# A change to a kernel

A Trainium2 kernel in Tile. Each change is traced through the code before it is run; then its result is given, and at the end why.

## The inputs

From the reference program:

~~~python
D_MODEL = 1024
BATCH = 1
SEQ = 256
DEPTH = 2
GRID_W = 64
CTX_LEN = 256
HEAD_DIM = 64
ROPE_BASE = 10000.0
EPS = 1e-6
NEG_INF = -1e30
Q_BLOCK = 128
MLA_HEADS = 8
MLA_NOPE = 64
MLA_ROPE = 32
MLA_V = 64
MLA_Q_RANK = 256
MLA_KV_RANK = 128
MLA_IN = MLA_Q_RANK + MLA_KV_RANK + MLA_ROPE
NA_HEADS = 8
NA_KR_MAX = 8
NA_KC = 16
NA_CB = 16
NA_KB = 2 * NA_KC
SWA_HEADS = 16
SWA_KV_HEADS = 2
SWA_WINDOW = 128
SWA_BLOCK = 128
D_FF = (-(-8 * D_MODEL // 3) + 255) // 256 * 256
EVEN_IN = MLA_IN + 3 * NA_HEADS * HEAD_DIM
EVEN_OUT = MLA_HEADS * MLA_V + NA_HEADS * HEAD_DIM
ODD_IN = (SWA_HEADS + 2 * SWA_KV_HEADS) * HEAD_DIM
ODD_OUT = SWA_HEADS * HEAD_DIM
N_EVEN = (DEPTH + 1) // 2
N_ODD = DEPTH // 2
GROUP_WIDTH = D_MODEL // 4
N_GROUPS = 5
MIX_WIDTH = N_GROUPS * GROUP_WIDTH
POOL_WINDOWS = (2, 4, 8, 16)
POOL_CH = GROUP_WIDTH // len(POOL_WINDOWS)
CONV_WIDTH = 31
SHORT_CONV_WIDTH = 3
DIFF_HEADS = 4
DIFF_HEAD_DIM = GROUP_WIDTH // (2 * DIFF_HEADS)
MEM_HEADS = 4
def setup_inputs(seed=0):
    out = dict(first_inputs(seed))
    for name, value in second_inputs(seed + 1).items():
        if name != "x":
            out[name + "_2"] = value
    return out
def setup_inputs(seed=0):
    import zlib
    import numpy as np
    out = dict(_drawn_inputs(seed))
    spreads = {}
    factors = {'mla_q_norm': 8.0,
     'mla_kv_norm': 8.0,
     'na_rel_bias': 8.0,
     'swa_sinks': 8.0,
     'conv_ln_g_2': 5.105,
     'conv_ln_b_2': 5.705,
     'diff_qk_norm_2': 6.627,
     'diff_subln_2': 6.081,
     'mem_norm_2': 4.293,
     'mem_qk_norm_2': 3.991,
     'group_norm_2': 2.784,
     'norm_ffn_2': 7.885}
    for name, (base, spread) in spreads.items():
        noise = np.random.default_rng([zlib.crc32(name.encode()), seed]).standard_normal(out[name].shape)
        drawn = base * np.exp(spread * noise) if base else spread * noise
        out[name] = jnp.asarray(drawn.astype(out[name].dtype))
    for name, factor in factors.items():
        out[name] = (out[name] * factor).astype(out[name].dtype)
    return out
~~~

## The kernel

This version passes the check below. Parts that the changes do not touch are left out, as marked.

~~~python
import math
from contextlib import ExitStack
import numpy as np
import concourse.bacc as _bacc
import concourse.bass as bass
import concourse.tile as tile
from concourse import mybir
from concourse.bass_utils import run_bass_kernel_spmd
FT = mybir.dt.float32
FR = mybir.dt.float32r
F16 = mybir.dt.float16
BF = mybir.dt.bfloat16
I32 = mybir.dt.int32
U32 = mybir.dt.uint32
AF = mybir.ActivationFunctionType
OP = mybir.AluOpType
AX = mybir.AxisListType
EPS = 1e-6
BIG = 1e30
DEPTH = 2
DFF = 2816
NFB = DFF // 128
WCH = 1024
POOL_WIN = (2, 4, 8, 16)
CONV_W = 31
CAND = [(a, b) for a in range(16) for b in range(16) if (a + 1) * (b + 1) <= 16]
# ... lines 27 to 37 stand in the diff
MIDK = 10
MQ, MN, MA = 1, 0, 3
NA = 64
GCH = (0, 64, 128)
# ... lines 42 to 44 left out
class Builder:
    def __init__(self, tc, i, out, stop=None):
        self.tc, self.nc, self.i, self.out, self.stop = tc, tc.nc, i, out, stop
        self.nlo = 0
        self.lo_pat = "gv"
    def pool(self, name, bufs=1, **kw):
        return self.tc.tile_pool(name=name, bufs=bufs, **kw)
    def stream(self, src, w=WCH):
        nc = self.nc
        raw = self.wp.tile([128, WCH], FT, name="raw", bufs=3)
        nc.sync.dma_start(raw[:, :w], src)
        hi = self.wp.tile([128, WCH], FR, name="hi", bufs=4)
# ... lines 57 to 62 left out
    def bank(self, tag, dt=FT):
        return self.pp.tile([128, 512], dt, name=tag, tag=tag, bufs=self.psb[tag])
    def mm3(self, out, wh, wl, xh, xl, start, stop):
        mm = self.nc.tensor.matmul
        mm(out, wh, xh, start=start, stop=False)
        mm(out, wh, xl, start=False, stop=False)
        mm(out, wl, xh, start=False, stop=stop)
    def lin(self, src, nblk, xh, xl, xs, T, evac, kc=8, tag="A", m=128, lead=1, first=False, last=0, mid=None, hooks=()):
# ... lines 71 to 102 left out
    def rstd(self, sets, T=256):
        return self.rs2(self.rs1(sets, T))
    def rs1(self, sets, T=256, pre=True):
        nc, V, sp = self.nc, self.nc.vector, self.sp
        nt = T // 128
# ... lines 108 to 112 left out
        for chunks, mat in sets:
            g = mat.shape[-1]
            offs.append((o, g))
            acc = None
            for j, a in enumerate(chunks):
# ... lines 118 to 121 left out
                if pre:
                    acc = sq
                if not pre or j == len(chunks) - 1:
                    for t in range(nt):
                        nc.tensor.matmul(cs[:, t * n + o:t * n + o + g], sq[:, t * 128:t * 128 + 128], mat,
# ... lines 127 to 129 left out
        N = nt * n
        v, y, t_ = self.tiny()
        yf = y.bitcast(FT)[:, :N]
        with self.tc.high_priority(offset=HPO):
            V.tensor_scalar(v[:, :N], cs[:, :N], EPS, None, op0=OP.add)
# ... lines 135 to 141 stand in the diff
        yf = y.bitcast(FT)
        V.tensor_scalar(y, v.bitcast(I32), 1, None, op0=OP.logical_shift_right)
        V.tensor_scalar(y, y, -1, 0x5F3759DF, op0=OP.mult, op1=OP.add)
        V.tensor_scalar(v, v, -0.5, None, op0=OP.mult)
        for _ in range(3):
            V.tensor_tensor(out=t_, in0=yf, in1=yf, op=OP.mult)
            V.tensor_tensor(out=t_, in0=t_, in1=v, op=OP.mult)
            V.scalar_tensor_tensor(yf, t_, 1.5, yf, op0=OP.add, op1=OP.mult)
    def sums_final(self, X, g1):
        nc, V, sp = self.nc, self.nc.vector, self.sp
        cs = self.bank("C")
        acc = [None, None]
        for k in range(8):
            for j in range(2):
# ... lines 156 to 159 left out
                else:
                    acc[j] = sp.tile([128, 256], FT, name="fm", bufs=2)
                    V.tensor_copy(acc[j], sq)
        for j in range(2):
            for t in range(2):
                nc.tensor.matmul(cs[:, 2 * j + t:2 * j + t + 1], acc[j][:, t * 128:t * 128 + 128], self.c1024,
# ... lines 166 to 168 left out
        with self.tc.high_priority(offset=HPO):
            V.tensor_scalar(v[:, 0:4], cs[:, 0:4], EPS, None, op0=OP.add)
            self.newton(y[:, 0:2], v[:, 0:2], t_[:, 0:2])
            V.tensor_tensor(out=t_[:, 2:4], in0=yf[:, 0:2], in1=yf[:, 0:2], op=OP.mult)
            V.tensor_tensor(out=v[:, 2:4], in0=cs[:, 2:4], in1=t_[:, 2:4], op=OP.mult)
            V.tensor_scalar(v[:, 2:4], v[:, 2:4], EPS, None, op0=OP.add)
# ... lines 175 to 180 stand in the diff
        for k in range(8):
            nc.scalar.activation(uh[:, k], X[:, k], AF.Copy, scale=gain[:, k:k + 1])
            V.scalar_tensor_tensor(ul[:, k], X[:, k], gain[:, k:k + 1], uh[:, k].bitcast(FT),
                                   op0=OP.mult, op1=OP.subtract)
        box = []
        def h1():
            box.append(self.sums(X) if final is None else self.sums_final(X, final))
        def h2():
            box[:] = self.rs2(box[0])
            r = self.sp.tile([128, 256], FT, name="rr", bufs=1)
            nc.scalar.copy(r, box[0])
            box.append(r)
# ... lines 193 to 204 stand in the diff
    def rs2(self, st):
        nc, V, sp = self.nc, self.nc.vector, self.sp
        yf, offs, n, nt = st
        T = nt * 128
        res = []
        bank, used = None, 512
        for o, g in offs:
            if used + T > 512:
                bank, used = self.bank("B"), 0
            for t in range(nt):
                c = t * n + o
                if g == 1:
                    st = yf[:, c:c + 1].to_broadcast([128, 128])
                else:
                    R = sp.tile([128, 128], FT, name="rs_R", bufs=1)
                    V.tensor_copy(R.rearrange("p (g k) -> p g k", g=g),
                                  yf[:, c:c + g, None].to_broadcast([128, g, 128 // g]))
                    st = R
                nc.tensor.matmul(bank[:, used + t * 128:used + t * 128 + 128], st, self.ident, start=True, stop=True)
            res.append(bank[:, used:used + T])
            used += T
        return res
    def split(self, hi, lo, src, he="s", le="v"):
        nc = self.nc
        if he == "s":
            nc.scalar.copy(hi, src)
        else:
            nc.vector.tensor_copy(hi, src)
        e = nc.vector if le == "v" else nc.gpsimd
        e.tensor_tensor(out=lo, in0=src, in1=hi.bitcast(FT), op=OP.subtract)
    def sums(self, X):
        return self.rs1([([X[:, k] for k in range(8)], self.c1024)])
    def norm_mod(self, H, l, b0, xh, xl, vs=None, st=None):
        nc, M = self.nc, self.M
        for v in vs or range(len(H)):
            X = H[v]
            r, = self.rs2(self.sums(X) if st is None else st)
            st = None
            s = slice(v * 256, v * 256 + 256)
            for k in range(8):
                t = self.sp.tile([128, self.SW], FT, name="nt", bufs=3)[:, :256]
# ... lines 246 to 249 left out
    def norm_gain(self, X, gain, xh, xl, T=256, keep=None):
        nc = self.nc
        X = X if isinstance(X, list) else [X[:, k] for k in range(8)]
# ... lines 253 to 255 left out
                t = self.sp.tile([128, self.SW], FT, name="nt", bufs=3)[:, :T]
# ... lines 257 to 273 left out
            X = self.cp.tile([128, 8, 256], FT, name="X")
# ... lines 275 to 302 left out
        self.ident, self.ones256 = self.mats[:, 0:128], self.mats[:, 128:256]
        self.c1024, self.c256, self.c128 = (self.mats[:, j:j + 1] for j in (256, 257, 258))
        self.c64, self.c32 = self.mats[:, 259:261], self.mats[:, 261:265]
        self.M = cp.tile([128, 2, 48, 2], FT, name="M")
    def col(self, name, n=1):
        o = PPO[name]
        return self.PP[:, o:o + n]
# ... lines 310 to 314 left out
    def mods(self, l, n, hooks=()):
        nc = self.nc
        ps = self.bank("B")
        for c in range(4):
            raw = self.wp.tile([128, WCH], FT, name="raw", bufs=3)
# ... lines 320 to 337 left out
            raw = self.wp.tile([128, WCH], FT, name="raw", bufs=3)
# ... lines 339 to 353 left out
        for _ in range(n):
            if self.todo:
                self.mod_cols(*self.todo.pop(0))
    def attend(self, S, nk, scale, V, o, sink=None):
        nc, sp, ap = self.nc, self.sp, self.atp
        st = sp.tile([128, 10], FT, name="st", bufs=4)
# ... lines 360 to 377 left out
        pts = ap.tile([128, 4, 256], FT, name="pts", bufs=2)
# ... lines 379 to 390 left out
        hh = fp.tile([128, NFB, T], FR, name="hh")
        hl = fp.tile([128, NFB, T], FR, name="hl")
        gate = {}
        def evac(n, ps):
            if n % 2 == 0:
                s = self.sp.tile([128, self.SW], FT, name="nt", bufs=3)
                nc.scalar.activation(s[:, :T], ps[:, :T], AF.Silu)
                gate[0] = s
            else:
                f = n // 2
                h = self.sp.tile([128, self.SW], FT, name="nt", bufs=3)
                nc.vector.tensor_tensor(out=h[:, :T], in0=gate[0][:, :T], in1=ps[:, :T], op=OP.mult)
                self.split(hh[:, f], hl[:, f], h[:, :T], he="v")
        return hh, hl, evac
    def swiglu_down(self, l, H, T, hh, hl, mid=None):
# ... lines 406 to 432 left out
    def first(self, X):
        nc, i, tc = self.nc, self.i, self.tc
        with ExitStack() as ctx:
            hp = ctx.enter_context(self.pool("hres"))
            C = hp.tile([128, 8, 256], FT, name="HC")
            H = [X, C]
# ... lines 439 to 447 left out
                xh = fp.tile([128, 8, 512], FR, name="xh")
                xl = fp.tile([128, 8, 512], FR, name="xl")
# ... lines 450 to 464 left out
            self.mkT = kv.tile([128, 2, 256], FT, name="mkT")
            self.mv = kv.tile([128, 2, 256], FT, name="mv")
# ... lines 467 to 469 left out
            self.mh = mp.tile([128, 8, 256], FR, name="mh")
# ... lines 471 to 477 left out
                xh = fp.tile([128, 8, 256], FR, name="xh")
                xl = fp.tile([128, 8, 256], FR, name="xl")
# ... lines 480 to 484 left out
    def start(self, H, xr, xh, xl):
        nc, i, M = self.nc, self.i, self.M
        V = nc.vector
        src = (i["x0"], i["c0"])
# ... lines 489 to 512 left out
        self.lo_pat = "gv"
    def att0(self, H, hp):
        nc, i, tc = self.nc, self.i, self.tc
        with self.pool("att0") as ap:
            self.atp = ap
            xh = ap.tile([128, 8, 512], FR, name="xh")
            xl = ap.tile([128, 8, 512], FR, name="xl")
            nqk = ap.tile([128, 8, 512], FT, name="nqk")
            self.start(H, nqk, xh, xl)
            mq = ap.tile([96, 8, 512], FT, name="mq")
            mk = ap.tile([96, 8, 512], FT, name="mk")
            mv = ap.tile([128, 4, 512], FT, name="mv")
# ... lines 525 to 533 left out
                def ev_q(n, ps):
                    nc.scalar.copy(pq[:, n], ps)
# ... lines 536 to 556 left out
                        t = self.sp.tile([128, self.SW], FT, name="nt", bufs=3)[:, :256]
# ... lines 558 to 610 left out
            with self.pool("att0b") as bp:
                self.atp = bp
                oh = ap.tile([128, 8, 512], FR, name="xh")
                ol = ap.tile([128, 8, 512], FR, name="xl")
# ... lines 615 to 618 left out
                for blk in range(8):
                    for cs, part in ((0, "l"), (256, "c")):
                        po = self.bank("B")
                        for hh in range(2):
                            if blk < 4:
# ... lines 624 to 626 left out
                                V = mv
                            else:
# ... lines 629 to 632 left out
                                V = nv
# ... lines 634 to 636 left out
                                bias = bp.tile([128, 2, 256], FT, name="bias", bufs=2)
# ... lines 638 to 661 left out
                M = self.M
# ... lines 663 to 672 left out
    def att1(self, H, hp):
        nc, i, tc, M = self.nc, self.i, self.tc, self.M
        with self.pool("att1") as ap:
            self.atp = ap
            self.lo_pat = LP1
            xh = ap.tile([128, 8, 512], FR, name="xh")
            xl = ap.tile([128, 8, 512], FR, name="xl")
# ... lines 680 to 711 left out
            def ev_q(n, ps):
                qr = ap.tile([128, 256], FT, name="qr", bufs=2)
                nc.scalar.copy(qr, ps[:, :256])
                rot(q[:, n], qr)
            for a, b in QCUT:
                self.lin(i["w_oq"][a:b], b - a, xh, xl, slice(0, 256), 256, lambda n, ps: ev_q(n + a, ps),
                         lead=1 if a else 3)
                if a == 0:
                    st = self.sums(H[1])
# ... lines 721 to 725 left out
            for b in range(8):
                if b == MEMB:
                    self.memnorm(0, self.mt, self.mh, self.ml)
                po = self.bank("B")
                for g in range(2):
                    ps_ = slice(g * 64, g * 64 + 64)
                    S = []
# ... lines 733 to 754 left out
    def mem_k(self, l, kt, mh, ml, mid=None):
# ... lines 756 to 762 left out
    def mem_v(self, l, mh, ml):
        self.nform(self.i["w_mv"][l], mh, ml, lambda t, ps: self.nc.scalar.copy(self.mv[:, t], ps[:, :256]), "A")
    def nform(self, src, xh, xl, evac, tag):
        nc = self.nc
        mm = nc.tensor.matmul
        ps = [self.bank(tag) for _ in range(2)]
        for c in range(2):
            hi, lo = self.stream(src[c])
            for t in range(2):
                s = slice(t * 128, t * 128 + 128)
                for kk in range(4):
                    k = 4 * c + kk
                    ws = slice(kk * 256, kk * 256 + 256)
                    mm(ps[t][:, :256], xh[:, k, s], hi[:, ws], start=k == 0, stop=False)
                    mm(ps[t][:, :256], xl[:, k, s], hi[:, ws], start=False, stop=False)
                    mm(ps[t][:, :256], xh[:, k, s], lo[:, ws], start=False, stop=k == 7)
        for t in range(2):
            evac(t, ps[t])
    def head_norm(self, items):
        rr = self.rstd([([src], mat) for src, _, mat, _ in items])
        for r, (src, dst, _, gain) in zip(rr, items):
            self.nc.vector.scalar_tensor_tensor(dst, src, gain, r, op0=OP.mult, op1=OP.mult)
# ... lines 785 to 792 stand in the diff
            gain, final = self.col(o + "norm_mix", 8), None
            if l == 0:
                final, g2 = self.col("final_norm", 8), gain
                gain = p.tile([128, 8], FT, name="g12")
                nc.vector.tensor_tensor(out=gain, in0=final, in1=g2, op=OP.mult)
# ... lines 798 to 810 stand in the diff
                    t = self.sp.tile([128, self.SW], FT, name="nt", bufs=3)
                    nc.vector.scalar_tensor_tensor(t, cat[:, 2 * g + b], gn[:, 2 * g + b:2 * g + b + 1], r,
                                                   op0=OP.mult, op1=OP.mult)
                    self.split(ch[:, b], cl[:, b], t)
                W = [self.stream(i["w_out2"][l, 2 * g + b]) for b in range(2)]
                for m in range(4):
                    bank = self.bank("A")
                    for n in (2 * m, 2 * m + 1):
                        s = slice(n * 128, n * 128 + 128)
                        ps = bank[:, (n % 2) * 256:(n % 2) * 256 + 256]
                        for b, (hi, lo) in enumerate(W):
# ... lines 822 to 881 stand in the diff
                self.dump(X)
        self.lo_pat = old
    def lam(self, l, p):
# ... lines 885 to 887 left out
        pr = p.tile([128, 2, 32], FT, name="dlp")
        nc.vector.tensor_tensor(out=pr, in0=dl[:, 0::2], in1=dl[:, 1::2], op=OP.mult)
        s = p.tile([128, 4], FT, name="dls")
        nc.vector.tensor_reduce(out=s[:, 0:2], in_=pr, axis=AX.X, op=OP.add)
        nc.scalar.activation(s[:, 2:4], s[:, 0:2], AF.Exp)
        init = 0.8 - 0.6 * math.exp(-0.3 * l)
        nc.vector.scalar_tensor_tensor(s[:, 0:1], s[:, 2:3], init, s[:, 3:4], op0=OP.add, op1=OP.subtract)
        nc.vector.tensor_scalar(s[:, 1:2], s[:, 0:1], -1.0, None, op0=OP.mult)
        return s[:, 1:2]
    def conformer(self, l, p, hp, cat):
        nc, i = self.nc, self.i
# ... lines 899 to 937 stand in the diff
        dist = p.tile([128, 2, 256], FT, name="dist")
        nc.sync.dma_start(dist, i["dist"])
        scale = 32.0 ** -0.5
        slopes = [2.0 ** (-8.0 * (h + 1) / 4) for h in range(4)]
        sub = p.tile([128, 1], FT, name="sub")
# ... lines 943 to 999 stand in the diff
        pw = p.tile([128, 2, 128], FT, name="plw")
        nc.sync.dma_start(pw, i["pool_w"][l])
        rc = p.tile([128, 2, 256], FT, name="prc")
        nc.sync.dma_start(rc, i["pool_rc"])
        W = 272
        s2 = p.tile([128, 2, W], FT, name="s2")
        s4 = p.tile([128, 2, W], FT, name="s4")
        tt = nc.vector.tensor_tensor
        pl = p.tile([128, 2, 256], FT, name="pl")
        c = slice(8, 264)
        tt(out=s2[:, :, 1:W], in0=up[:, :, 0:W - 1], in1=up[:, :, 1:W], op=OP.add)
        tt(out=s4[:, :, 2:W - 1], in0=s2[:, :, 1:W - 2], in1=s2[:, :, 3:W], op=OP.add)
        tt(out=pl[0:64, 0], in0=s2[0:64, 0, c], in1=rc[0:64, 0], op=OP.mult)
        tt(out=pl[64:128, 0], in0=s4[64:128, 0, c], in1=rc[64:128, 0], op=OP.mult)
        s8 = p.tile([128, W], FT, name="s8")
        tt(out=s8[:, 4:W - 3], in0=s4[:, 1, 2:W - 5], in1=s4[:, 1, 6:W - 1], op=OP.add)
        tt(out=pl[0:64, 1], in0=s8[0:64, c], in1=rc[0:64, 1], op=OP.mult)
        s16 = p.tile([128, 256], FT, name="s16")
        tt(out=s16, in0=s8[:, 4:260], in1=s8[:, 12:268], op=OP.add)
        tt(out=pl[64:128, 1], in0=s16[64:128], in1=rc[64:128, 1], op=OP.mult)
        tt(out=pl, in0=pl, in1=up[:, :, c], op=OP.subtract)
        sc = self.col(o + "pool_scale", 2)
        for b in range(2):
            ps = self.bank("B")
            nc.tensor.matmul(ps[:, :256], pw[:, b], pl[:, b], start=True, stop=True)
            nc.vector.tensor_scalar(cat[:, b], ps[:, :256], sc[:, b:b + 1], None, op0=OP.mult)
    def peer(self, l, X):
        nc, i = self.nc, self.i
        o = f"2{l}"
        old = self.lo_pat
        self.lo_pat = "g"
        mm = nc.tensor.matmul
        with self.pool(f"peer{l}") as p:
            xh = p.tile([128, 8, 256], FR, name="xh")
            xl = p.tile([128, 8, 256], FR, name="xl")
# ... lines 1035 to 1040 left out
            def utile(n):
                hi, lo = self.stream(i["peer_u"][l, n])
                ps = self.bank("B")
# ... lines 1044 to 1047 left out
            with self.pool(f"route{l}") as rp:
                sc = [rp.tile([128, 16, 128], FT, name=f"sc{t}") for t in range(2)]
                subs = {}
                def score(n, q, sub):
                    s = self.bank("C")
                    for t in range(2):
                        mm(s[:, t * 128:t * 128 + 128], q[:, t * 128:t * 128 + 128], sub, start=True, stop=True)
# ... lines 1055 to 1066 stand in the diff
                u = [rp.tile([128, 8, 256], FR, name=n) for n in ("uh", "ul")]
                self.norm_lin(X, self.col(o + "norm_ffn", 8), i["peer_wq"][l, 0:NQ], NQ, u, xh, xl, ev_q)
                self.lin(i["peer_wq"][l, NQ:], 16 - NQ, xh, xl, slice(0, 256), 256, lambda n, ps: ev_q(n + NQ, ps))
                utile(0)
                while pend:
                    score(*pend.pop(0))
                res = [self.route(rp, sc[t]) for t in range(2)]
                for n in range(1, GCH[1]):
                    utile(n)
                    if n == RB:
                        for t in range(2):
                            self.route_end(rp, res[t], t, rt)
            with self.pool(f"vp{l}") as vp:
                acc = [[self.bank("A") for _ in range(2)] for _ in range(2)]
                act.append(vp.tile([128, NSLOT - NA, 256], FT, name="act1"))
# ... lines 1082 to 1140 left out
                if l + 1 < DEPTH:
                    mt = [vp.tile([128, 4, 256], FT, name=f"mt{j}", tag="o1", bufs=2) for j in range(2)]
                    mh = p.tile([128, 8, 256], FR, name="mh", tag="xh")
                    ml = p.tile([128, 8, 256], FR, name="ml", tag="xl")
                    self.memnorm(l + 1, mt, mh, ml)
                for t in range(2):
# ... lines 1147 to 1149 left out
                    for b in range(2):
                        pt = self.bank("C")
                        for k in range(4):
                            nc.tensor.transpose(pt[:, k * 128:k * 128 + 128],
                                                y[:, (4 * b + k) * 128:(4 * b + k) * 128 + 128], self.ident)
                        x = X[:, 4 * b:4 * b + 4, t * 128:t * 128 + 128]
                        nc.vector.tensor_tensor(out=x, in0=pt.rearrange("p (a b) -> p a b", a=4), in1=x, op=OP.add)
                if l + 1 < DEPTH:
                    kt = vp.tile([128, 2, 256], FT, name="kt", tag="oe")
                    self.mem_k(l + 1, kt, mh, ml)
                    self.mem_kn(l + 1, kt)
                    self.mem_v(l + 1, mh, ml)
        self.lo_pat = old
    def route(self, rp, sc):
        nc = self.nc
        V = nc.vector
        tv = rp.tile([128, 16, 16], FT, name="tv")
# ... lines 1167 to 1173 stand in the diff
            V.max(val[:, 8:16], tmp)
            V.max_index(idx[:, 8:16], val[:, 8:16], tmp)
        for n in range(16):
            top16(tv[:, n], ti[:, n], sc[:, n], 128)
        V.tensor_copy(tf, ti)
        cand = rp.tile([128, 8, NCAND], FT, name="cand")
        cidx = rp.tile([128, 8, NCAND], FT, name="cidx")
# ... lines 1181 to 1215 left out
        be = rp.tile([128, 8, 16], FT, name="be", bufs=2)
        V.tensor_tensor(out=be, in0=bv, in1=bv[:, :, 0:1].to_broadcast([128, 8, 16]), op=OP.subtract)
        return res, be
    def route_end(self, rp, rb, t, rt):
        nc = self.nc
        V = nc.vector
        res, be = rb
        self.tc.keep_in_program_order(nc.scalar.activation(be, be, AF.Exp))
        sm = rp.tile([128, 8], FT, name="sm")
        V.tensor_reduce(out=sm, in_=be, axis=AX.X, op=OP.add)
        V.reciprocal(sm, sm)
        V.scalar_tensor_tensor(res[:, 2], be, GSC, sm[:, :, None].to_broadcast([128, 8, 16]), op0=OP.mult, op1=OP.mult)
        pt = self.bank("C")
# ... lines 1229 to 1231 left out
        with self.tc.high_priority(offset=HPO):
# ... lines 1233 to 1264 left out
    rows, cols = (t // 64).astype(np.float32), (t % 64).astype(np.float32)
    def rope(dim):
        half = dim // 2
# ... lines 1268 to 1275 left out
    r0 = np.zeros((128, 2, 256), np.float32)
# ... lines 1277 to 1279 left out
    r1 = np.stack([np.concatenate([c, c]), np.concatenate([s, s])], 1)
    qc, kc = np.arange(128) % 64, np.arange(256) % 64
    st = np.clip(qc - 8, 0, 48)
# ... lines 1283 to 1286 left out
    dist = np.abs((np.arange(2)[None, :, None] * 128 + p[:, None, None]) - t[None, None, :]).astype(np.float32)
# ... lines 1288 to 1293 left out
def _layout(a):
# ... lines 1295 to 1310 left out
        put(o + "diff_q", np.tile(a["diff_qk_norm_2"][l, 0], 4)[:, None])
        put(o + "diff_k", np.tile(a["diff_qk_norm_2"][l, 1], 4)[:, None])
# ... lines 1313 to 1315 left out
        put(o + "mem_q", np.tile(a["mem_qk_norm_2"][l, 0], 2)[:, None])
# ... lines 1317 to 1343 left out
    hq = np.arange(1024).reshape(16, 64)
    perm = np.concatenate([np.concatenate([hq[b], hq[b + 8]]) for b in range(8)])
# ... lines 1346 to 1351 left out
                          for l in range(DEPTH)])
    d["w_down"] = np.stack([_tblk(a["ffn_w_down"][l]) for l in range(DEPTH)])
    d["memT"] = _tok(a["mem_2"][0])
    d["w_mk"] = np.stack([_tblk(a["w_mem_kv_2"][l][:, :256]) for l in range(DEPTH)])
# ... lines 1356 to 1362 stand in the diff
    d["w_dv"] = np.stack([_nblk(w[l][:, 5 * G:6 * G], 4) for l in range(DEPTH)])
    d["lamb"] = np.broadcast_to(a["diff_lambda_2"][:, None], (DEPTH, 128, 4, 32))
    d["conv_pw"] = np.stack([_tblk(a["conv_pw_2"][l]).reshape(2, 128, 2, 128).transpose(1, 0, 2, 3)
                             for l in range(DEPTH)])
    pw = np.zeros((DEPTH, 128, 2, 128), f)
    for g in range(4):
        s = slice((g % 2) * 64, (g % 2) * 64 + 64)
        pw[:, s, g // 2, s] = a["pool_w_2"][:, g]
    d["pool_w"] = pw
# ... lines 1372 to 1387 left out
~~~

## The check

Each version is built for the chip and then run in the instruction-level simulator with its race detector on. The run must end, and the outputs must be finite and agree with the reference within bounds. A version can fail by a data race, a semaphore race, a deadlock, NaN or inf, wrong values, a read of memory that it has not written, or a refusal by the build. The simulator fills memory that was never written with NaN and refuses most reads of bytes that still belong to an earlier tile. Tile gives a tile its slot at its first write; tiles of one tag take their slots in the order in which the code first writes them, while other ready work may be reordered; a deadlock over slots is found when the kernel is built. The race detector takes semaphore waits and drains, with what follows from them, as order. Queue order serves between TensorE's matmuls and transposes, except in the row-tile case below; on another engine it does not order a compute instruction's write after an earlier compute instruction's read, whatever the distance. It also counts as data races, when nothing orders them, two engines on one PSUM bank and 32-partition quadrant, reads included; two matmuls from different row tiles of one tiling mode into one bank and quadrant; and two Pool instructions in which different Q7 cores both read or both write the same 16 partitions, the cores being counted from each operand's start partition. A wait on an engine's compute instruction covers its earlier compute instructions. Most reads of SBUF or PSUM bytes last written under another tensor's name are refused, padding included.

## Change 1, to the kernel above

~~~diff
--- before.py
+++ after.py
@@ -27,11 +27,14 @@
 NCAND = len(CAND)
 GSC = 2.0 ** 14
 NSLOT = 90
-GORD = (3, 4, 0, 1, 2)
+SEQ = ("qk hq dv hn cg mv d0 mq d1 mh mn up d2 sa d3 sb cv po r0 r3 dh dn r2 m0 g0 g3 m1 g2 cm cn r4 g4 r1 g1").split()
+NM = 8
 PTAPS = 0
 HPO = 2000
 NL = 2, 6
-NQ = 4
+LPM = "gv"
+NQ = 7
+XLP = "vv"
 MEMB = 2
 LP1 = "gv"
 QCUT = (0, 2), (2, 5), (5, 8)
@@ -135,7 +138,7 @@
             self.newton(y[:, :N], v[:, :N], t_[:, :N])
         return yf, offs, n, nt
     def tiny(self):
-        return (self.sp.tile([128, 32], FT, name="rs_v", bufs=2), self.sp.tile([128, 32], I32, name="rs_y", bufs=2),
+        return (self.sp.tile([128, 32], FT, name="rs_v", bufs=2), self.sp.tile([128, 32], I32, name="rs_y", bufs=6),
                 self.sp.tile([128, 32], FT, name="rs_t", bufs=2))
     def newton(self, y, v, t_):
         V = self.nc.vector
@@ -175,6 +178,11 @@
             self.newton(y[:, 2:4], v[:, 2:4], t_[:, 2:4])
             V.tensor_tensor(out=yf[:, 2:4], in0=yf[:, 2:4], in1=yf[:, 0:2], op=OP.mult)
         return yf, [(2, 1), (0, 1)], 1, 2
+    def scaled(self, dst, ps, r):
+        if r is None:
+            self.nc.scalar.copy(dst, ps)
+        else:
+            self.nc.vector.tensor_tensor(out=dst, in0=ps, in1=r, op=OP.mult)
     def norm_lin(self, X, gain, src, n, u, xh, xl, evac, final=None):
         nc, V = self.nc, self.nc.vector
         uh, ul = u
@@ -193,12 +201,10 @@
             for k in range(8):
                 t = self.sp.tile([128, self.SW], FT, name="nt", bufs=3)[:, :256]
                 V.scalar_tensor_tensor(t, X[:, k], gain[:, k:k + 1], box[0], op0=OP.mult, op1=OP.mult)
-                self.split(xh[:, k], xl[:, k], t, le="g" if k % 2 else "v")
+                self.split(xh[:, k], xl[:, k], t, le=XLP[k % 2])
         def ev(j, ps):
-            t = self.sp.tile([128, self.SW], FT, name="nt", bufs=3)[:, :256]
-            V.tensor_tensor(out=t, in0=ps[:, :256], in1=box[-1], op=OP.mult)
-            evac(j, t)
-        self.lin(src, n, uh, ul, slice(0, 256), 256, ev, lead=n, hooks={NL[0]: h1, NL[1]: h2})
+            evac(j, ps[:, :256], box[-1])
+        self.lin(src, n, uh, ul, slice(0, 256), 256, ev, lead=4, hooks={NL[0]: h1, NL[1]: h2})
         if final is not None:
             for k in range(8):
                 V.scalar_tensor_tensor(X[:, k], X[:, k], final[:, k:k + 1], box[1], op0=OP.mult, op1=OP.mult)
@@ -785,8 +791,7 @@
     def mixer(self, l, X):
         nc, i = self.nc, self.i
         o = f"2{l}"
-        full = slice(0, 256)
-        old, self.lo_pat = self.lo_pat, "gv"
+        old, self.lo_pat = self.lo_pat, LPM
         with self.pool(f"mix{l}") as p, ExitStack() as late:
             xh = p.tile([128, 8, 256], FR, name="xh")
             xl = p.tile([128, 8, 256], FR, name="xl")
@@ -798,13 +803,71 @@
             cat = p.tile([128, 10, 256], FT, name="cat")
             lam = self.lam(l, p)
             gn = self.col(o + "group_norm", 10)
-            def lin(a, b, ev):
-                self.lin(i["w_in2"][l, a:b], b - a, xh, xl, full, 256, lambda n, ps: ev(n, ps[:, :256]),
-                         lead=1)
+            hp = p.tile([128, 2, 256 + CONV_W - 1], FT, name="hp")
+            nc.gpsimd.memset(hp, 0.0)
+            sg = p.tile([128, 2, 256], FT, name="sg")
+            half = CONV_W // 2
+            qk = p.tile([128, 4, 256], FT, name="qk")
+            qkn = p.tile([128, 4, 256], FT, name="qkn")
+            dv = p.tile([128, 2, 256], FT, name="dv")
+            mqt = p.tile([128, 2, 256], FT, name="mqt")
+            mqn = p.tile([128, 2, 256], FT, name="mqn")
+            up = p.tile([128, 2, 256 + 16], FT, name="up")
+            nc.gpsimd.memset(up, 0.0)
+            zp = p.tile([128, 2, 258], FT, name="zp")
+            nc.gpsimd.memset(zp, 0.0)
+            cg = p.tile([128, 2, 256], FT, name="cg")
+            st = {}
+            def ev_in(n, ps, r=None):
+                if n < 4:
+                    self.scaled(qk[:, n], ps, r)
+                elif n < 8:
+                    if r is not None:
+                        t = self.sp.tile([128, self.SW], FT, name="nt", bufs=3)[:, :256]
+                        self.scaled(t, ps, r)
+                        ps = t
+                    if n < 6:
+                        nc.scalar.activation(sg[:, n - 4], ps, AF.Sigmoid)
+                    else:
+                        nc.vector.tensor_tensor(out=hp[:, n - 6, half:half + 256], in0=sg[:, n - 6], in1=ps,
+                                                op=OP.mult)
+                elif n < 10:
+                    nc.scalar.copy(mqt[:, n - 8], ps)
+                elif n < 12:
+                    nc.scalar.copy(up[:, n - 10, 8:264], ps)
+                else:
+                    b = n % 2
+                    if n < 14:
+                        nc.scalar.copy(cg[:, b], ps)
+                    elif n < 16:
+                        nc.vector.tensor_tensor(out=zp[:, b, 1:257], in0=cg[:, b], in1=ps, op=OP.mult)
+                    else:
+                        y = p.tile([128, 256], FT, name="scy", bufs=2)
+                        w = self.col(o + "sconv", 6)
+                        nc.vector.tensor_scalar(y, zp[:, b, 0:256], w[:, 3 * b:3 * b + 1], None, op0=OP.mult)
+                        for t in (1, 2):
+                            nc.vector.scalar_tensor_tensor(y, zp[:, b, t:t + 256], w[:, 3 * b + t:3 * b + t + 1], y,
+                                                           op0=OP.mult, op1=OP.add)
+                        nc.vector.tensor_tensor(out=cat[:, 6 + b], in0=y, in1=ps, op=OP.mult)
+            def lin(a, b):
+                self.lin(i["w_in2"][l, a:b], b - a, xh, xl, slice(0, 256), 256,
+                         lambda n, ps: ev_in(a + n, ps[:, :256]))
+            with self.pool(f"mixu{l}") as pu:
+                u = [pu.tile([128, 8, 256], FR, name=n) for n in ("uh", "ul")]
+                self.norm_lin(X, gain, i["w_in2"][l, 0:NM], NM, u, xh, xl, ev_in, final)
+            q = self.atp = late.enter_context(self.pool(f"mixq{l}"))
+            D, dnorm = self.diff(l, q, qkn, dv, lam, cat)
+            cf = self.conformer(l, q, hp, cat)
+            def heads1(k, items):
+                st[k] = self.rs1([([src], mat) for src, _, mat, _ in items]), items
+            def heads2(k):
+                h, items = st.pop(k)
+                for r, (src, dst, _, gain) in zip(self.rs2(h), items):
+                    nc.vector.scalar_tensor_tensor(dst, src, gain, r, op0=OP.mult, op1=OP.mult)
+            def group1(g):
+                st[g] = self.rs1([([cat[:, 2 * g], cat[:, 2 * g + 1]], self.c256)])
             def group(g):
-                if self.stop == f"cat{l}":
-                    return
-                r, = self.rstd([([cat[:, 2 * g], cat[:, 2 * g + 1]], self.c256)])
+                r, = self.rs2(st.pop(g))
                 ch = q.tile([128, 2, 256], FR, name="ch", bufs=2)
                 cl = q.tile([128, 2, 256], FR, name="cl", bufs=2)
                 for b in range(2):
@@ -822,60 +885,36 @@
                             self.mm3(ps, hi[:, s], lo[:, s], ch[:, b], cl[:, b], b == 0, b == 1)
                     x = X[:, 2 * m:2 * m + 2].rearrange("p a b -> p (a b)")
                     nc.vector.tensor_tensor(out=x, in0=bank, in1=x, op=OP.add)
-            hp = p.tile([128, 2, 256 + CONV_W - 1], FT, name="hp")
-            nc.gpsimd.memset(hp, 0.0)
-            sg = p.tile([128, 2, 256], FT, name="sg")
-            half = CONV_W // 2
-            def ev_conv(n, ps):
-                if n < 2:
-                    nc.scalar.activation(sg[:, n], ps, AF.Sigmoid)
-                else:
-                    nc.vector.tensor_tensor(out=hp[:, n - 2, half:half + 256], in0=sg[:, n - 2], in1=ps, op=OP.mult)
-            with self.pool(f"mixu{l}") as up:
-                u = [up.tile([128, 8, 256], FR, name=n) for n in ("uh", "ul")]
-                self.norm_lin(X, gain, i["w_in2"][l, 0:4], 4, u, xh, xl, ev_conv, final)
+            def mem_v():
                 if l == 0:
                     self.mem_v(0, self.mh, self.ml)
                     self.memctx.close()
-            q = self.atp = late.enter_context(self.pool(f"mixq{l}"))
-            qk = p.tile([128, 4, 256], FT, name="qk")
-            qkn = p.tile([128, 4, 256], FT, name="qkn")
-            lin(4, 8, lambda n, ps: nc.scalar.copy(qk[:, n], ps))
-            self.head_norm([(qk[:, n], qkn[:, n], self.c32, self.col(o + ("diff_q" if n < 2 else "diff_k")))
-                            for n in range(4)])
-            dv = p.tile([128, 2, 256], FT, name="dv")
-            self.nform(i["w_dv"][l], xh, xl, lambda t, ps: nc.scalar.copy(dv[:, t], ps[:, :256]), "A")
-            mqt = p.tile([128, 2, 256], FT, name="mqt")
-            mqn = p.tile([128, 2, 256], FT, name="mqn")
-            lin(8, 10, lambda n, ps: nc.scalar.copy(mqt[:, n], ps))
-            self.head_norm([(mqt[:, n], mqn[:, n], self.c64, self.col(o + "mem_q")) for n in range(2)])
-            up = p.tile([128, 2, 256 + 16], FT, name="up")
-            nc.gpsimd.memset(up, 0.0)
-            lin(10, 12, lambda n, ps: nc.scalar.copy(up[:, n, 8:264], ps))
-            zp = p.tile([128, 2, 258], FT, name="zp")
-            nc.gpsimd.memset(zp, 0.0)
-            cg = p.tile([128, 2, 256], FT, name="cg")
-            def ev_sc(n, ps):
-                b = n % 2
-                if n < 2:
-                    nc.scalar.copy(cg[:, b], ps)
-                elif n < 4:
-                    nc.vector.tensor_tensor(out=zp[:, b, 1:257], in0=cg[:, b], in1=ps, op=OP.mult)
-                else:
-                    y = p.tile([128, 256], FT, name="scy", bufs=2)
-                    w = self.col(o + "sconv", 6)
-                    nc.vector.tensor_scalar(y, zp[:, b, 0:256], w[:, 3 * b:3 * b + 1], None, op0=OP.mult)
-                    for t in (1, 2):
-                        nc.vector.scalar_tensor_tensor(y, zp[:, b, t:t + 256], w[:, 3 * b + t:3 * b + t + 1], y,
-                                                       op0=OP.mult, op1=OP.add)
-                    nc.vector.tensor_tensor(out=cat[:, 6 + b], in0=y, in1=ps, op=OP.mult)
-            lin(12, 18, ev_sc)
-            self.diff(l, q, qkn, dv, lam, cat)
-            self.conformer(l, q, hp, cat)
-            self.memattn(l, q, mqn, cat)
-            self.pooling(l, q, up, cat)
-            for g in GORD:
-                group(g)
+            steps = {
+                "qk": lambda: None,
+                "hq": lambda: heads1("hq", [(qk[:, n], qkn[:, n], self.c32,
+                                             self.col(o + ("diff_q" if n < 2 else "diff_k"))) for n in range(4)]),
+                "hn": lambda: heads2("hq"),
+                "dv": lambda: self.nform(i["w_dv"][l], xh, xl, lambda t, ps: nc.scalar.copy(dv[:, t], ps[:, :256]),
+                                         "A"),
+                "cg": lambda: lin(NM, 8) if NM < 8 else None,
+                "mq": lambda: lin(8, 10), "up": lambda: lin(10, 12), "sa": lambda: lin(12, 15),
+                "sb": lambda: lin(15, 18),
+                "mh": lambda: heads1("mh", [(mqt[:, n], mqn[:, n], self.c64, self.col(o + "mem_q"))
+                                            for n in range(2)]),
+                "mn": lambda: heads2("mh"), "mv": mem_v,
+                "dh": lambda: heads1("dh", dnorm), "dn": lambda: heads2("dh"),
+                "cv": cf[0], "cm": cf[1], "cn": cf[2],
+                "po": lambda: self.pooling(l, q, up, cat),
+            }
+            for k in range(4):
+                steps[f"d{k}"] = lambda k=k: D(k)
+            for k in range(2):
+                steps[f"m{k}"] = lambda k=k: self.memattn(k, mqn, cat)
+            for g in range(5):
+                steps[f"r{g}"] = lambda g=g: group1(g)
+                steps[f"g{g}"] = lambda g=g: group(g)
+            for k in SEQ:
+                steps[k]()
             if self.stop == f"cat{l}":
                 nc.sync.dma_start(self.out, cat)
             if self.stop == f"xm{l}":
@@ -899,39 +938,45 @@
         o = f"2{l}"
         w = self.col(o + "conv", 2 * CONV_W)
         acc = p.tile([128, 2, 256], FT, name="cacc")
-        for b in range(2):
-            c = b * CONV_W
-            part = None
-            for t in range(CONV_W - PTAPS, CONV_W):
-                pr = p.tile([128, 256], FT, name="cpr", bufs=3)
-                nc.scalar.activation(pr, hp[:, b, t:t + 256], AF.Copy, scale=w[:, c + t:c + t + 1])
+        st = []
+        def taps():
+            for b in range(2):
+                c = b * CONV_W
+                part = None
+                for t in range(CONV_W - PTAPS, CONV_W):
+                    pr = p.tile([128, 256], FT, name="cpr", bufs=3)
+                    nc.scalar.activation(pr, hp[:, b, t:t + 256], AF.Copy, scale=w[:, c + t:c + t + 1])
+                    if part is not None:
+                        nc.gpsimd.tensor_tensor(out=pr, in0=pr, in1=part, op=OP.add)
+                    part = pr
+                nc.vector.tensor_scalar(acc[:, b], hp[:, b, 0:256], w[:, c:c + 1], None, op0=OP.mult)
+                for t in range(1, CONV_W - PTAPS):
+                    nc.vector.scalar_tensor_tensor(acc[:, b], hp[:, b, t:t + 256], w[:, c + t:c + t + 1], acc[:, b],
+                                                   op0=OP.mult, op1=OP.add)
                 if part is not None:
-                    nc.gpsimd.tensor_tensor(out=pr, in0=pr, in1=part, op=OP.add)
-                part = pr
-            nc.vector.tensor_scalar(acc[:, b], hp[:, b, 0:256], w[:, c:c + 1], None, op0=OP.mult)
-            for t in range(1, CONV_W - PTAPS):
-                nc.vector.scalar_tensor_tensor(acc[:, b], hp[:, b, t:t + 256], w[:, c + t:c + t + 1], acc[:, b],
-                                               op0=OP.mult, op1=OP.add)
-            if part is not None:
-                nc.vector.tensor_tensor(out=acc[:, b], in0=acc[:, b], in1=part, op=OP.add)
-        pw = p.tile([128, 2, 2, 128], FT, name="pw")
-        nc.sync.dma_start(pw, i["conv_pw"][l])
-        ps = self.bank("C")
-        for b in range(2):
-            nc.tensor.matmul(ps[:, :256], self.ones256, acc[:, b], start=b == 0, stop=b == 1)
-        for b in range(2):
-            nc.vector.tensor_tensor(out=acc[:, b], in0=acc[:, b], in1=ps[:, :256], op=OP.subtract)
-        r, = self.rstd([([acc[:, 0], acc[:, 1]], self.c256)])
-        y = p.tile([128, 2, 256], FT, name="cy")
-        g, b_ = self.col(o + "ln_g", 2), self.col(o + "ln_b", 2)
-        for b in range(2):
-            nc.vector.tensor_tensor(out=acc[:, b], in0=acc[:, b], in1=r, op=OP.mult)
-            nc.scalar.activation(y[:, b], acc[:, b], AF.Silu, bias=b_[:, b:b + 1], scale=g[:, b:b + 1])
-        for n in range(2):
-            ps = self.bank("B")
-            for k in range(2):
-                nc.tensor.matmul(ps[:, :256], pw[:, n, k], y[:, k], start=k == 0, stop=k == 1)
-            nc.scalar.copy(cat[:, 2 + n], ps[:, :256])
+                    nc.vector.tensor_tensor(out=acc[:, b], in0=acc[:, b], in1=part, op=OP.add)
+        def mean():
+            ps = self.bank("C")
+            for b in range(2):
+                nc.tensor.matmul(ps[:, :256], self.ones256, acc[:, b], start=b == 0, stop=b == 1)
+            for b in range(2):
+                nc.vector.tensor_tensor(out=acc[:, b], in0=acc[:, b], in1=ps[:, :256], op=OP.subtract)
+            st.append(self.rs1([([acc[:, 0], acc[:, 1]], self.c256)]))
+        def tail():
+            r, = self.rs2(st[0])
+            pw = p.tile([128, 2, 2, 128], FT, name="pw")
+            nc.sync.dma_start(pw, i["conv_pw"][l])
+            y = p.tile([128, 2, 256], FT, name="cy")
+            g, b_ = self.col(o + "ln_g", 2), self.col(o + "ln_b", 2)
+            for b in range(2):
+                nc.vector.tensor_tensor(out=acc[:, b], in0=acc[:, b], in1=r, op=OP.mult)
+                nc.scalar.activation(y[:, b], acc[:, b], AF.Silu, bias=b_[:, b:b + 1], scale=g[:, b:b + 1])
+            for n in range(2):
+                ps = self.bank("B")
+                for k in range(2):
+                    nc.tensor.matmul(ps[:, :256], pw[:, n, k], y[:, k], start=k == 0, stop=k == 1)
+                nc.scalar.copy(cat[:, 2 + n], ps[:, :256])
+        return taps, mean, tail
     def diff(self, l, p, qkn, dv, lam, cat):
         nc, i = self.nc, self.i
         o = f"2{l}"
@@ -943,57 +988,58 @@
         init = 0.8 - 0.6 * math.exp(-0.3 * l)
         nc.vector.tensor_scalar(sub, self.col(o + "subln"), 1.0 - init, None, op0=OP.mult)
         ot = p.tile([128, 2, 256], FT, name="dot")
-        for b in range(2):
-            po = self.bank("B")
-            for hh in range(2):
-                h = 2 * b + hh
-                hs = slice(32 * h, 32 * h + 32)
-                a = p.tile([128, 2, 256], FT, name="da", bufs=2)
+        po = {}
+        def head(h):
+            b, hh = divmod(h, 2)
+            hs = slice(32 * h, 32 * h + 32)
+            if hh == 0:
+                po[b] = self.bank("B")
+            a = p.tile([128, 2, 256], FT, name="da", bufs=2)
+            for q in range(2):
+                S = self.bank("A")
+                for j in range(2):
+                    nc.tensor.matmul(S[:, j * 256:j * 256 + 256], qkn[hs, j, q * 128:q * 128 + 128],
+                                     qkn[hs, 2 + j], start=True, stop=True)
+                e = p.tile([128, 2, 256], FT, name="de", bufs=2)
+                st = self.sp.tile([128, 10], FT, name="st", bufs=4)
+                nc.vector.scalar_tensor_tensor(e, dist[:, q, None, :].to_broadcast([128, 2, 256]),
+                                               -slopes[h] / scale, S.rearrange("p (a b) -> p a b", a=2),
+                                               op0=OP.mult, op1=OP.add)
+                nc.vector.reduce_max(st[:, 0:2], e, axis=AX.X)
+                nc.vector.tensor_scalar(st[:, 2:4], st[:, 0:2], -scale, None, op0=OP.mult)
+                for j in range(2):
+                    nc.scalar.activation(e[:, j], e[:, j], AF.Exp, bias=st[:, 2 + j:3 + j], scale=scale,
+                                         accum_out=st[:, 4 + j:5 + j])
+                nc.vector.reciprocal(st[:, 6:8], st[:, 4:6])
+                nc.vector.tensor_scalar(e[:, 1], e[:, 1], st[:, 7:8], lam, op0=OP.mult, op1=OP.mult)
+                nc.vector.scalar_tensor_tensor(a[:, q], e[:, 0], st[:, 6:7], e[:, 1], op0=OP.mult, op1=OP.add)
+            pt = self.bank("C")
+            for k in range(2):
                 for q in range(2):
-                    S = self.bank("A")
-                    for j in range(2):
-                        nc.tensor.matmul(S[:, j * 256:j * 256 + 256], qkn[hs, j, q * 128:q * 128 + 128],
-                                         qkn[hs, 2 + j], start=True, stop=True)
-                    e = p.tile([128, 2, 256], FT, name="de", bufs=2)
-                    st = self.sp.tile([128, 10], FT, name="st", bufs=4)
-                    nc.vector.scalar_tensor_tensor(e, dist[:, q, None, :].to_broadcast([128, 2, 256]),
-                                                   -slopes[h] / scale, S.rearrange("p (a b) -> p a b", a=2),
-                                                   op0=OP.mult, op1=OP.add)
-                    nc.vector.reduce_max(st[:, 0:2], e, axis=AX.X)
-                    nc.vector.tensor_scalar(st[:, 2:4], st[:, 0:2], -scale, None, op0=OP.mult)
-                    for j in range(2):
-                        nc.scalar.activation(e[:, j], e[:, j], AF.Exp, bias=st[:, 2 + j:3 + j], scale=scale,
-                                             accum_out=st[:, 4 + j:5 + j])
-                    nc.vector.reciprocal(st[:, 6:8], st[:, 4:6])
-                    nc.vector.tensor_scalar(e[:, 1], e[:, 1], st[:, 7:8], lam, op0=OP.mult, op1=OP.mult)
-                    nc.vector.scalar_tensor_tensor(a[:, q], e[:, 0], st[:, 6:7], e[:, 1], op0=OP.mult, op1=OP.add)
-                pt = self.bank("C")
-                for k in range(2):
-                    for q in range(2):
-                        nc.tensor.transpose(pt[:, k * 256 + q * 128:k * 256 + q * 128 + 128],
-                                            a[:, q, k * 128:k * 128 + 128], self.ident)
-                pts = p.tile([128, 2, 256], FT, name="dpt", bufs=2)
-                nc.scalar.copy(pts.rearrange("p a b -> p (a b)"), pt)
-                for k in range(2):
-                    nc.tensor.matmul(po[hh * 64:hh * 64 + 64, :256], dv[:, k, h * 64:h * 64 + 64], pts[:, k],
-                                     start=k == 0, stop=k == 1)
-            nc.scalar.copy(ot[:, b], po[:, :256])
-        self.head_norm([(ot[:, b], cat[:, 4 + b], self.c64, sub) for b in range(2)])
-    def memattn(self, l, p, mqn, cat):
+                    nc.tensor.transpose(pt[:, k * 256 + q * 128:k * 256 + q * 128 + 128],
+                                        a[:, q, k * 128:k * 128 + 128], self.ident)
+            pts = p.tile([128, 2, 256], FT, name="dpt", bufs=2)
+            nc.scalar.copy(pts.rearrange("p a b -> p (a b)"), pt)
+            for k in range(2):
+                nc.tensor.matmul(po[b][hh * 64:hh * 64 + 64, :256], dv[:, k, h * 64:h * 64 + 64], pts[:, k],
+                                 start=k == 0, stop=k == 1)
+            if hh:
+                nc.scalar.copy(ot[:, b], po[b][:, :256])
+        return head, [(ot[:, b], cat[:, 4 + b], self.c64, sub) for b in range(2)]
+    def memattn(self, b, mqn, cat):
         nc = self.nc
-        for b in range(2):
-            po = self.bank("B")
-            for hh in range(2):
-                hs = slice(hh * 64, hh * 64 + 64)
-                h = 2 * b + hh
-                S = []
-                sb = self.bank("A")
-                for q in range(2):
-                    nc.tensor.matmul(sb[:, q * 256:q * 256 + 256], mqn[hs, b, q * 128:q * 128 + 128],
-                                     self.mkT[hs, b], start=True, stop=True)
-                    S.append(sb[:, q * 256:q * 256 + 256])
-                self.attend(S, 2, 0.125, lambda k, h=h: self.mv[:, k, h * 64:h * 64 + 64], po[hs, :256])
-            nc.scalar.copy(cat[:, 8 + b], po[:, :256])
+        po = self.bank("B")
+        for hh in range(2):
+            hs = slice(hh * 64, hh * 64 + 64)
+            h = 2 * b + hh
+            S = []
+            sb = self.bank("A")
+            for q in range(2):
+                nc.tensor.matmul(sb[:, q * 256:q * 256 + 256], mqn[hs, b, q * 128:q * 128 + 128],
+                                 self.mkT[hs, b], start=True, stop=True)
+                S.append(sb[:, q * 256:q * 256 + 256])
+            self.attend(S, 2, 0.125, lambda k, h=h: self.mv[:, k, h * 64:h * 64 + 64], po[hs, :256])
+        nc.scalar.copy(cat[:, 8 + b], po[:, :256])
     def pooling(self, l, p, up, cat):
         nc, i = self.nc, self.i
         o = f"2{l}"
@@ -1055,12 +1101,12 @@
                     for t in range(2):
                         nc.vector.tensor_copy(sc[t][:, n], s[:, t * 128:t * 128 + 128])
                 pend = []
-                def ev_q(n, ps):
+                def ev_q(n, ps, r=None):
                     if n % 4 == 0:
                         subs[0] = rp.tile([128, 4, 128], FT, name="sub", bufs=2)
                         nc.sync.dma_start(subs[0], i["subk"][l, :, n:n + 4])
                     q = rp.tile([128, 256], FT, name="q", bufs=2)
-                    nc.scalar.copy(q, ps[:, :256])
+                    self.scaled(q, ps[:, :256], r)
                     pend.append((n, q, subs[0][:, n % 4]))
                     if n > 0:
                         score(*pend.pop(0))
@@ -1167,7 +1213,7 @@
         ti = rp.tile([128, 16, 16], U32, name="ti")
         tf = rp.tile([128, 16, 16], FT, name="tf")
         def top16(val, idx, src, w):
-            tmp = rp.tile([128, 128], FT, name="tmp", bufs=2)[:, :w]
+            tmp = rp.tile([128, 128], FT, name="tmp", bufs=1)[:, :w]
             V.max(val[:, 0:8], src)
             V.max_index(idx[:, 0:8], val[:, 0:8], src)
             V.match_replace(tmp, val[:, 0:8], src, -3.0e38)
@@ -1356,7 +1402,7 @@
     d["w_mv"] = np.stack([_nblk(a["w_mem_kv_2"][l][:, 256:], 4) for l in range(DEPTH)])
     w = a["w_in_2"]
     G = 256
-    cols = np.concatenate([np.arange(2 * G, 3 * G), np.arange(G, 2 * G), np.arange(3 * G, 5 * G),
+    cols = np.concatenate([np.arange(3 * G, 5 * G), np.arange(2 * G, 3 * G), np.arange(G, 2 * G),
                            np.arange(9 * G, 10 * G), np.arange(0, G), np.arange(8 * G, 9 * G),
                            np.arange(6 * G, 7 * G), np.arange(7 * G, 8 * G)])
     d["w_in2"] = np.stack([_tblk(w[l][:, cols]) for l in range(DEPTH)])
~~~

### Trace

1. Hunks in order.
   - Constants: `GORD` gives way to `SEQ`; `NM = 8`, `LPM`, `NQ` 4 to 7, `XLP = "vv"`.
   - `tiny`: `rs_y` bufs 2 to 6.
   - `scaled` is new: Scalar copy, or Vector multiply by `r`.
   - `norm_lin`: low split by `XLP`, evac receives `(j, ps, box[-1])`, lead fixed at 4.
   - `mixer`: tiles hoisted, one `ev_in`, blocks 0..7 through `norm_lin`, steps run by `SEQ`, `mem_v` and `memctx.close()` moved past the opening of `mixq`.
   - `conformer` splits into taps, mean and tail. `diff` returns `head` and a norm list. `memattn` handles one block.
   - `ev_q` takes `r`; `tmp` bufs 2 to 1; the columns of `w_in2` are reordered.

2. Column order against `ev_in`. New order: `3G..5G` (blocks 0-3), `2G..3G` (4-5), `G..2G` (6-7), the rest unchanged from block 8. Formerly `2G` was the sigmoid gate (0-1), `G` the conv value (2-3) and `3G..5G` was qk. `ev_in`: n<4 writes `qk[:, n]`; 4 and 5 write `sg[:, n - 4]`; 6 and 7 write `hp[:, n - 6]` with `sg[:, n - 6]`. Host and kernel agree. `b = n % 2` gives 12,13 to `cg` 0,1; 14,15 to `zp` 0,1; 16,17 to `cat` 6,7. "sa" is 12..14 and "sb" 15..17, with `a + n` giving 12, 13, 14, then 15, 16, 17.

3. Is `box[-1]` always the SBUF copy? Without `final`, `h2` leaves `[bank view, r]`; with it, `[r0, r1, r]`. In both cases the last is tile `rr`, a copy of `box[0]`. `scaled` then has one PSUM input (`ps`) and one SBUF input, within Vector's limit of one PSUM tensor input. The closing scaling still reads `box[1]`, a view of a B bank.
   That bank stays alive across 8 blocks, but `ev_in` takes no B bank.

4. Does `h2` run before the first `ev`? Formerly n=4, lead=4 with hook keys 2 and 6, and `ev(0)` needed `box[-1]`. The lead group is still four blocks. The body of `lin` is left out, so its treatment of hooks after the lead group cannot be read; key 6 fired with only four blocks, which fits keys that count k within the lead group. No printed line shows the hooks firing again for blocks 4..7.

5. Slots in the lead group. Lead 4 uses four A banks and four `hi` tiles (bufs=4), as before. Block 4 needs the bank that `ev(0)` frees, and `ev(0)` waits on `h2`, which uses B and `rr`; neither waits on block 4. In the peer, `ev_q(1)` calls `score(0)`, which takes a C bank, with the sums already evacuated into `rs_v`. For the larger NQ, `q` bufs=2 has one pending; at n=2 the slot of q0 is requested after `score(0)` was written out. The new `sub` at n=4 takes slot 1, and at n=8 takes slot 0 after `score(3)`. The remainder uses `ev_q(n + NQ, ps)`, so n=7 stays in `sub` of n=4..7. No cycle.

6. `nt` bufs=3: `ev_in` for 4..7 writes `t`, then reads it at once through Sigmoid or the multiply, before another `nt` is requested. The eight `nt` tiles of `h2` are each consumed by their `split`. With `XLP` both low parts run on Vector from SBUF, a legal case already used by default in `split`.

7. Order of `SEQ`, producer before reader.
   - qk from `norm_lin`; "hq" then "hn" write `qkn`; "dv" precedes d0.
   - "mq", "mh", "mn" precede m0; "mv" writes `self.mv` for l=0 before m0, and for l=1 the previous peer wrote it.
   - "up" precedes "po"; "po" writes `cat` 0,1 before r0.
   - "sb" finishes `cat` 6,7 before r3.
   - d3 precedes dh and dn, which write `cat` 4,5 before r2.
   - "cv", "cm", "cn" write `cat` 2,3 before r1.
   - m0 and m1 precede r4.
   Every key exists in `steps`, and each g pops its own r once. `k=k` and `g=g` bind the loop variables.

8. Live `rs_y` slots when sums and use are apart. After r0: 1; r3: 2; dh: 3; dn: 2; r2: 3; g0: 2; g3: 1; g2: 0; cm: 1; cn: 0; r4 and r1 one each. Peak 3 of 6. With two slots, dh would have waited on g0, later in the code; six closes that. `rs_v` and `rs_t` are last read inside the Newton chain, so two suffice.

9. PSUM held across steps. `po[0]` is first written in d0 and copied in d1; between them stands only "mq", which uses A by default (`tag="A"`). `po[1]` spans d2, sa, d3; again A only. `head` itself asks for A and C. "hn" obtains two B banks for four 256-wide results and both are read before d0, so B has one holder across a step. `po` is keyed by `b`, so the second half writes the bank of the first.

10. Row tiles. In `head`, both matmuls of one S bank use rows `hs`, the same tile. A later head on that A bank, or the 128-row matmuls of "mq", must wait for Vector's read of S, which itself waited on the matmuls. The halves of `po` differ in output columns, 0..63 and 64..127, with the full 128 contraction rows: different quadrants, so each start flag clears only its own half.

11. Moved `memctx.close()`. It formerly ran with `mix0` and `mixu` open; now `mix0` and `mixq` are open. `mh` is read by `mem_v` before the close, in code order. Space: mem, at least 8 KiB for `mh` and probably 16 with `ml`, now overlaps `mixq`. Printed tiles of `mixq` come to about 50 KiB (dist 2, cacc 2, da/de/dpt 12, pts 8, ch/cl 8, dot/pw/cy 6, pooling about 11). With `mix` near 53 this makes about 120. The peer holds xh/xl 16, uh/ul 16, sc 16, an activation store for 64 slots of 1 KiB, and route tiles: above that. The full totals cannot be formed from the printed lines.

12. `rs_y` adds 4 × 128 = 512 bytes; `tmp` loses 128 × 4 = 512 in the route pool. At the peer's peak the two cancel. With one `tmp`, the next `match_replace` must wait for the preceding `max_index`, both Vector and earlier in code; a tracked WAR, no cycle.

13. New order of memory use. The memsets of `hp`, `up` and `zp` precede the copies into their middles, and the borders are read as zero. `conformer` allocates `cacc` in q and "cv" writes all of it before "cm". The pooling and tail DMAs precede their readers. `memattn(k, mqn, cat)` matches its signature, and `self.atp` is already `mixq`. Parameter `l` is no longer needed there.

14. Numbers. The addition order of groups into X changes from 3,4,0,1,2 to 0,3,2,4,1. Three more q blocks get their scale after the matmul, algebraically equal since `r` varies by token, the free axis. Rounding in fp32 shifts slightly; routing ties stay a small risk.

15. Weighing: no fault is established. The riskiest new access is the delayed read of `rs_y` by `rs2` after other sums, closed by `name="rs_y", bufs=6` against a peak of three. Remaining risks are hidden hook handling in `lin` for blocks past the lead group, and space while mem and `mixq` overlap. The forecast is a pass.

Verdict before the run: it passes the check (chance of passing: 82 in 100).

### Result

The version passed the check.

## Why change 1 passed

A near version deadlocked:

~~~text
DeadlockException: Deadlock detected!
Tile rs_y_10564 (needed by I-10567, InstTensorScalarPtr from kernel.py::146) is waiting for a slot of tag 'rs_y' (without tag= or offset=, a tile's tag is its name) of pool 'small2' (bufs=2); all of that tag's slots are held by rs_y_10515, rs_y_10539.
Tile hi_10887 (needed by I-10888, InstTensorCopy from kernel.py::60) is waiting for a slot of tag 'hi' (without tag= or offset=, a tile's tag is its name) of pool 'weights' (bufs=4); all of that tag's slots are held by hi_10679, hi_10685, hi_10760, hi_10766.
[cut]
~~~

From that version to this one:

~~~diff
--- before.py
+++ after.py
@@ -139,5 +139,5 @@
         return yf, offs, n, nt
     def tiny(self):
-        return (self.sp.tile([128, 32], FT, name="rs_v", bufs=2), self.sp.tile([128, 32], I32, name="rs_y", bufs=2),
+        return (self.sp.tile([128, 32], FT, name="rs_v", bufs=2), self.sp.tile([128, 32], I32, name="rs_y", bufs=6),
                 self.sp.tile([128, 32], FT, name="rs_t", bufs=2))
     def newton(self, y, v, t_):
@@ -1214,5 +1214,5 @@
         tf = rp.tile([128, 16, 16], FT, name="tf")
         def top16(val, idx, src, w):
-            tmp = rp.tile([128, 128], FT, name="tmp", bufs=2)[:, :w]
+            tmp = rp.tile([128, 128], FT, name="tmp", bufs=1)[:, :w]
             V.max(val[:, 0:8], src)
             V.max_index(idx[:, 0:8], val[:, 0:8], src)
~~~

The new `SEQ` separates `rs1`, which writes an `rs_y` tile, from `rs2`, which reads it. The tightest stretch is `r0 r3 dh dn r2 m0 g0 g3 m1 g2`. Live tiles run 1 after `r0`, 2 after `r3`, 3 after `dh`, 2 after `dn`, 3 after `r2`, then 2, 1 and 0 after `g0`, `g3` and `g2`. The line that holds this is `name="rs_y", bufs=6`: six slots against a peak of three.

The near version has `bufs=2` there. Its message shows `rs_y_10564` waiting with both slots held by `rs_y_10515` and `rs_y_10539`. Likely these are the tiles of `r0` and `r3`, with `dh` waiting, the first point at which the code needs a third. The instruction named, an `InstTensorScalarPtr`, fits the first write of `y`, in `newton`. `dn` needs the `dh` tile itself. `g0`, whose `rs2` is the first step that would free a slot, writes a B bank, and tiles of one tag are first written in code order, so it must follow the B bank of `dn`. The full `hi` tag is likely the other side of that jam: weight streams queued for steps that cannot finish; the cut message does not show the whole cycle.

The rule comes from the message and the task's statement on slots: a tag's tiles take slots in code order. Here an `rs_y` slot frees only after its tile's last reader.

On a chip. No chip run of this version is shown, and a pass in the simulator leaves that open.

The trace in hindsight. The forecast was right. Step 8 decided it: the counts 1, 2, 3, 2, 3, 2, 1, 0 recount correctly, and it predicted that with two slots `dh` would wait on `g0`, which agrees with the near version's message as far as that names tiles. Step 4 rested on the left-out body of `lin` for hook firing, step 5 on an unprinted A-bank count, and step 11 on incomplete space totals. The pass settles these doubts for the build and the simulator: the hooks serve eight blocks, the pools fit, and the moved `memctx.close()` is accepted. The result also shows that the changed group order and the three more q blocks scaled after the matmul, raised in step 14, stay within the check's bounds.

To carry over. When a change splits a helper so that its result tile is produced in one step and read several steps later, walk the new step order, count the live tiles of that tag at each step, and compare the peak with `bufs`.
